# A change to a kernel

A Trainium2 kernel in raw Bass. Each change is traced through the code before it is run; then its result is given, and at the end why.

## The inputs

From the reference program:

~~~python
D_MODEL = 1024
BATCH = 1
SEQ = 512
DEPTH = 2
DEC_BATCH = 8
DEC_SEQ = 16
PAST_LEN = 256
CHUNK = 64
EPS = 1e-6
N_EVEN = (DEPTH + 1) // 2
N_ODD = DEPTH // 2
A_HEADS = 4
A_DK = 128
A_DV = 128
A_KW = A_HEADS * A_DK
A_VW = A_HEADS * A_DV
B_HEADS = 4
B_DK = 128
B_DV = 128
B_KW = B_HEADS * B_DK
B_VW = B_HEADS * B_DV
ROPE_BASE = 10000.0
IN0_WIDTH = 2 * A_KW + 2 * A_VW + 2 * B_KW + 2 * B_VW
MIX_WIDTH = A_VW + B_VW
C_HEADS = 4
C_INNER = 2 * D_MODEL
C_DH = C_INNER // C_HEADS
C_CONV = 4
C_BLOCK = 4
C_NBLK = C_INNER // C_BLOCK
D_FF = -(-8 * D_MODEL // (3 * 256)) * 256
kernel_name = 'hybrid_hgrn2_retnet_mlstm_stream_step'
_drawn_inputs = setup_inputs
def setup_inputs(seed: int = 0) -> dict:
    key = jax.random.key(seed)
    ks = iter(jax.random.split(key, 48))
    f32 = jnp.float32
    nrm = lambda shape, scale: scale * jax.random.normal(next(ks), shape, f32)
    gain = lambda shape: 1.0 + 0.05 * jax.random.normal(next(ks), shape, f32)
    return {
        'x_prompt': nrm((BATCH, SEQ, D_MODEL), 1.0),
        'x_sample': nrm((DEC_BATCH, DEC_SEQ, D_MODEL), 1.0),
        'state_hgrn': nrm((N_EVEN, DEC_BATCH, A_HEADS, A_DK, A_DV), 0.5),
        'state_ret': nrm((N_EVEN, DEC_BATCH, B_HEADS, B_DK, B_DV), 0.5),
        'state_mlstm_c': nrm((N_ODD, DEC_BATCH, C_HEADS, C_DH, C_DH), 0.1),
        'state_mlstm_n': nrm((N_ODD, DEC_BATCH, C_HEADS, C_DH), 0.1),
        'state_mlstm_m': nrm((N_ODD, DEC_BATCH, C_HEADS), 1.0),
        'state_conv': nrm((N_ODD, DEC_BATCH, C_CONV - 1, C_INNER), 1.0),
        'norm_mix': gain((DEPTH, D_MODEL)),
        'norm_ffn': gain((DEPTH, D_MODEL)),
        'norm_final': gain((D_MODEL,)),
        'w_in0': nrm((N_EVEN, D_MODEL, IN0_WIDTH), D_MODEL ** -0.5),
        'lb_logits': nrm((N_EVEN + 1, A_KW), 0.5),
        'hgrn_norm': gain((N_EVEN, A_DV)),
        'ret_norm': gain((N_EVEN, B_DV)),
        'w_out0': nrm((N_EVEN, MIX_WIDTH, D_MODEL), MIX_WIDTH ** -0.5),
        'w_up1': nrm((N_ODD, D_MODEL, 2 * C_INNER), D_MODEL ** -0.5),
        'conv_w': nrm((N_ODD, C_CONV, C_INNER), C_CONV ** -0.5),
        'conv_b': nrm((N_ODD, C_INNER), 0.02),
        'w_q1': nrm((N_ODD, C_NBLK, C_BLOCK, C_BLOCK), C_BLOCK ** -0.5),
        'w_k1': nrm((N_ODD, C_NBLK, C_BLOCK, C_BLOCK), C_BLOCK ** -0.5),
        'w_v1': nrm((N_ODD, C_NBLK, C_BLOCK, C_BLOCK), C_BLOCK ** -0.5),
        'w_ig': nrm((N_ODD, 3 * C_INNER, C_HEADS), (3 * C_INNER) ** -0.5),
        'b_ig': nrm((N_ODD, C_HEADS), 0.1),
        'w_fg': nrm((N_ODD, 3 * C_INNER, C_HEADS), (3 * C_INNER) ** -0.5),
        'b_fg': jnp.linspace(3.0, 6.0, C_HEADS, dtype=f32)[None, :] + nrm((N_ODD, C_HEADS), 0.1),
        'mlstm_norm': gain((N_ODD, C_DH)),
        'mlstm_skip': gain((N_ODD, C_INNER)),
        'w_down1': nrm((N_ODD, C_INNER, D_MODEL), C_INNER ** -0.5),
        'w_ffn_gate': nrm((DEPTH, D_MODEL, D_FF), D_MODEL ** -0.5),
        'w_ffn_up': nrm((DEPTH, D_MODEL, D_FF), D_MODEL ** -0.5),
        'w_ffn_down': nrm((DEPTH, D_FF, D_MODEL), D_FF ** -0.5),
    }
def setup_inputs(seed=0):
    import zlib
    import numpy as np
    out = dict(_drawn_inputs(seed))
    spreads = {}
    factors = {'mlstm_norm': 2.968, 'mlstm_skip': 4.634}
    for name, (base, spread) in spreads.items():
        noise = np.random.default_rng([zlib.crc32(name.encode()), seed]).standard_normal(out[name].shape)
        drawn = base * np.exp(spread * noise) if base else spread * noise
        out[name] = __import__('jax').numpy.asarray(drawn.astype(out[name].dtype))
    for name, factor in factors.items():
        out[name] = (out[name] * factor).astype(out[name].dtype)
    return out
~~~

## The kernel

This version passes the check below. Parts that the changes do not touch are left out, as marked.

~~~python
from contextlib import ExitStack
import concourse.bass as bass
from concourse import mybir
F32 = mybir.dt.float32
F32R = mybir.dt.float32r
U8 = mybir.dt.uint8
ACT = mybir.ActivationFunctionType
ALU = mybir.AluOpType
P = 128
D = 1024
SEQ, NB, TS = 512, 8, 16
NP = SEQ // P
T = SEQ + NB * TS
HT = T // 2
KD = D // P
H = 4
FF_PARTS = (16, 6)
CI = 16
KH = 4
DH = KH * P
NCONV = 4
GW = 32
XS = NCONV - 1 + TS
XW = NCONV - 1 + SEQ + NB * XS
# ... lines 25 to 31 left out
FF_UNITS = sum(2 * f + 8 * (2 if f > 8 else 1) for f in FF_PARTS)
U_FF0 = U_OUT0 + 8
U_UP1 = U_FF0 + FF_UNITS
U_DN1 = U_UP1 + 32
U_FF1 = U_DN1 + 16
N_UNITS = U_FF1 + FF_UNITS
PAR = {}
# ... lines 39 to 44 left out
CON = {}
# ... lines 46 to 51 left out
class Steps:
    def __init__(self, sem, names, base=0):
        self.sem, self.names, self.n, self.base = sem, {x: i + 1 for i, x in enumerate(names)}, len(names), base
    def at(self, name, r=0):
        return r * self.n + self.base + self.names[name]
    def rounds(self, r):
        return r * self.n + self.base
def trunk(nc, io):
    ctx = ExitStack()
    with ctx:
        sem = lambda name: ctx.enter_context(nc.semaphore(name))
        top = [16512]
        def sb(name, shape, dt=F32, at=None):
            n = mybir.dt.size(dt)
            for x in shape[1:]:
                n *= x
            n = (n + 31) // 32 * 32
            if at is None:
                off = top[0]
                top[0] += n
            else:
                off = at[0]
                at[0] += n
            assert top[0] <= 229312, (name, top[0])
            return nc.alloc_sbuf_tensor_at(name, shape, dt, offset=off)
        xT = sb("xT", [P, KD, T])
        at_h = top[0]
# ... lines 79 to 81 left out
        wraw = [sb(f"wraw{s}", [P, KD, P]) for s in range(2)]
        whi, wlo = zip(*[(sb(f"whi{s}", [P, KD, P], F32R), sb(f"wlo{s}", [P, KD, P], F32R)) for s in range(2)])
        at_a = top[0]
        ah = sb("ah", [P, CI, T], F32R)
        top[0] = at_a + CI * XW * 4
        al = sb("al", [P, CI, T], F32R)
# ... lines 88 to 127 left out
        psd = [ctx.enter_context(nc.psum_tensor(f"psd{s}", [P, 2, 512], F32)) for s in range(2)]
        psm = ctx.enter_context(nc.psum_tensor("psm", [P, 4, 512], F32))
        w_loaded = [sem(f"w_loaded{s}") for s in range(2)]
        w_taken = sem("w_taken")
        w_high = sem("w_high")
        w_split = sem("w_split")
        pe_unit = sem("pe_unit")
        evac = [sem(f"evac{s}") for s in range(2)]
# ... lines 136 to 145 left out
        def pe_dense(pe, n, g, hi, lo, k0=0, nk=8, first=True, last=True, ready=None, between=None,
                     ks=None, more=False, ready_high=None):
            ks = list(range(nk)) if ks is None else ks
            (nc_, ne), (gc, ge) = n, g
            slot, pair = nc_ % 2, gc % 2
            pe.wait_ge(w_split, nc_ + 2 * ne + 1)
            if first and not (isinstance(ge, int) and gc + 2 * ge < 2):
                pe.wait_ge(evac[pair], gc // 2 + ge)
            for k in ks:
                if ready_high is not None:
                    pe.wait_ge(*ready_high(k))
                elif ready is not None:
                    pe.wait_ge(*ready(k))
                x0, x1 = halves(hi, k0 + k)
                l0, l1 = halves(lo, k0 + k)
                wh, wl = whi[slot][:, k, :], wlo[slot][:, k, :]
                o0, o1 = psd[pair][:, 0, 0:HT], psd[pair][:, 1, 0:HT]
                st, en = first and k == ks[0], last and not more and k == ks[-1]
                pe.matmul(o0, wh, x0, start=st, stop=False)
                pe.matmul(o1, wh, x1, start=st, stop=False)
                if ready_high is not None:
                    pe.wait_ge(*ready(k))
                pe.matmul(o0, wh, l0, start=False, stop=False)
                pe.matmul(o1, wh, l1, start=False, stop=False)
                pe.matmul(o0, wl, x0, start=False, stop=en)
                mm = pe.matmul(o1, wl, x1, start=False, stop=en)
                if k == nk // 2 - 1 and between is not None:
                    between()
            if not more:
                mm.then_inc(pe_unit, 1)
        class Norm:
# ... lines 177 to 205 left out
            def begin(self, v):
                v.memset(nacc[:], 0.0).then_inc(self.acc_done, 1)
            def add(self, v, k, s):
                if isinstance(k, int) and k == KD - 1:
                    return
                v.wait_ge(self.sq_done, k + 1)
                v.wait_ge(self.acc_done, k + 1)
                v.tensor_tensor(nacc[:], nacc[:], sq[s][:], ALU.add).then_inc(self.acc_done, 1)
# ... lines 214 to 240 left out
            def ready(self, k):
                return self.lo_done[k % 2], k // 2 + 1
            def pe(self, p):
# ... lines 244 to 250 left out
                last = sq[(KD - 1) % 2]
# ... lines 252 to 261 left out
        G_DN1 = G_UP1 + 32
# ... lines 263 to 271 left out
        norm3 = Norm("n3", PAR["ffn"] + 8, G_N3, U_FF1, lambda k: left(G_DN1 + k))
# ... lines 273 to 390 left out
        def in0_unit(pe, h, j, between=None, **ready):
# ... lines 392 to 598 left out
        kept = sem("kept")
        x1, h1, r1 = [16512], [at_h], [at_m]
        xp = sb("xp", [P, CI, XW], at=[at_a])
        xc = sb("xc", [P, CI, T], at=[at_a + CI * XW * 4])
        qkp = sb("mqk", [P, 2, KH, T], at=h1)
        tv = sb("mtv", [P, 2, NP + 1, DH], at=h1)
        qT, kT, ktok, vtok = qkp[:, 0], qkp[:, 1], tv[:, 0], tv[:, 1]
# ... lines 606 to 623 left out
        cst = sb("cst", [P, CI, NB, NCONV - 1], at=r2)
        cpo = sb("cpo", [P, CI, NCONV - 1], at=r2)
        gt = sb("gt", [P, CI, 8], at=r2)
        gC = sb("gC", [P, CI, GW], at=r2)
        gX = sb("gX", [P, CI, GW], at=r2)
        gsel = sb("gsel", [P, GW], at=r2)
        wgx = sb("wgx", [P, 3, CI, 4, 8], at=r2)
        assert r2[0] <= 229312, r2[0]
# ... lines 632 to 634 left out
        assert x1[0] <= at_h
        r3, x3, q3 = [r1[0]], [16512], [at_w]
        Cp = sb("Cp", [P, KH, DH], at=r3)
        ztp = sb("ztp", [P, KH, SEQ], at=x3)
        blk = [sb(f"blk{s}", [P, 3, P], at=x3) for s in range(2)]
        zts = sb("zts", [P, KH, T - SEQ], at=x3)
        em = sb("em", [P, T], at=x3)
        rs = sb("rs", [P, T], at=x3)
        assert x3[0] <= at_h
        Cs = {x: sb(f"Cs{x}", [P, NB // 2, DH], at=q3) for x in "ABC"}
# ... lines 645 to 651 stand in the diff
        qz = sb("qz", [P, 2, KH, P], at=r3)
        rt = sb("rt", [P, KH, P], at=r3)
        sqs = sb("sqs", [P, KH, P], at=r3)
        xs = sb("xs", [P, KH, P], at=r3)
        assert r3[0] <= 229312, r3[0]
        flat = lambda p: p.rearrange("p a c -> p (a c)")
        pD = [flat(psd[s][:, :, :]) for s in range(2)]
        pM = [flat(psm[:, 2 * s:2 * s + 2, :]) for s in range(2)]
        B = [psd[0][:, 0, :], psd[0][:, 1, :], psd[1][:, 0, :], psd[1][:, 1, :]]
        U = [B[2], B[3], bank[2], bank[3]]
        off_at = lambda c: T + P * sum(NP - 1 - i for i in range(c))
        tiles5 = range(NP + 1)
# ... lines 664 to 669 stand in the diff
                self.pad = sem("m_pad")
                self.conv = sem("m_conv")
                self.xc = sem("m_xc")
                self.zsil = sem("m_zsil")
# ... lines 674 to 677 left out
                self.gS = Steps(sem("m_gS"), ["pre", "abs", "exp", "ln", "E", "W", "a"])
# ... lines 679 to 681 left out
                self.P = Steps(sem("m_P"), [(x, k) for k in kts for x in ("qk", "v", "tk")]
                               + ["rM", "rW", "rE", "sc", "off"] + [("num", f) for f in kts] + ["den"]
# ... lines 684 to 687 left out
                self.V = Steps(sem("m_V"), [(x, k) for k in kts for x in ("v", "x")]
# ... lines 689 to 691 left out
                               + [x for u in units for x in ({0: ["qn", "nsd"], 1: ["nP", "nS", "dmax", "dmaxS"],
                                  3: [("xc", k) for k in kts]}.get(u, [])
                                  + [("C", u, j) for j in kts])])
                self.S = Steps(sem("m_S"), [(x, k) for k in kts for x in ("k", "x", "q", "tk")]
                               + ["em", "exp"] + [("off", i) for i in range(NOFF)] + ["qz0", "qz1"]
                               + [("num", f) for f in kts] + ["dn", "dnS", "D", "DS", ("Cp", 0)]
                               + [("sq", k) for k in kts] + [("Cp", 1), ("Cp", 2), "lnv", "rs", ("Cp", 3), "rt"])
                self.G = Steps(sem("m_G"), [("h", k) for k in range(1, KH)] + [("s", k) for k in range(1, KH)] + ["sD"])
                self.PT = Steps(sem("m_PT"), ["tok", "sumS", "varS"])
                self.VT = Steps(sem("m_VT"), [("ln", k) for k in kts] + [("sk", 0), ("sk", 1), "xcS", ("sk", 2), ("sk", 3)]
                                + [("lnS", k) for k in kts] + [("skS", k) for k in kts])
                self.ST = Steps(sem("m_ST"), ["numS", "sqS", "lnvS", "rsS"] + [("hi", k) for k in kts] + ["hiS"])
                self.GT = Steps(sem("m_GT"), [("z", k) for k in kts] + [("lo", k) for k in kts] + ["zS", "loS"])
                self.B = sem("m_B")
                self.X = sem("m_X")
                self.qz0 = sem("m_qz0")
                self.cin = {x: sem(f"m_cin{x}") for x in "ABCDEF"}
# ... lines 709 to 720 stand in the diff
                dst = xp[:, bass.ds(2 * i + s, 1), :].rearrange("p a c -> p (a c)")
                src = psd[g % 2]
                a.activation(dst[:, NCONV - 1:NCONV - 1 + HT], src[:, 0, 0:HT], ACT.Copy)
                a.activation(dst[:, NCONV - 1 + HT:NCONV - 1 + SEQ], src[:, 1, 0:SEQ - HT], ACT.Copy)
                a.activation(streams(dst, NCONV - 1, TS), src[:, 1, SEQ - HT:HT].rearrange("p (b c) -> p b c", c=TS),
                             ACT.Copy).then_inc(evac[g % 2], 1)
            def silu_x(self, a, ft, s):
                a.wait_ge(self.conv, 4 * ft + 4)
                a.activation(xc[:, bass.ds(ft, 1), :].rearrange("p a c -> p (a c)"), cv[s][:], ACT.Silu)\
                    .then_inc(self.xc, 1)
            def conv_tile(self, v, ft, s, later):
                g = G_UP1 + s
                if later:
                    v.wait_ge(self.xc, ft - 1)
                v.wait_ge(evac[g % 2], g // 2 + (ft - s) // 2 + 1 if isinstance(ft, int) else g // 2 + self.i + 1)
                src = xp[:, bass.ds(ft, 1), :].rearrange("p a c -> p (a c)")
                out = (cv[s][:, 0:SEQ], cv[s][:, SEQ:T].rearrange("p (b c) -> p b c", c=TS))
                for tap in range(NCONV):
                    w = par[:, bass.ds(PAR["convw"] + CI * tap + ft, 1)]
                    part = (src[:, tap:tap + SEQ], streams(src, tap, TS))
                    if tap:
                        v.wait_ge(self.conv, 4 * ft + tap)
                    for n in range(2):
# ... lines 744 to 746 left out
                        else:
                            ins = v.scalar_tensor_tensor(out[n], part[n], w, out[n], ALU.mult, ALU.add)
                    ins.then_inc(self.conv, 1)
            def act(self, a):
                a.wait_ge(norm2.v_done, KD)
                a.dma_start(io["x_kept"], xT[:]).then_inc(kept, 16)
# ... lines 753 to 756 left out
                a.dma_start(cst[:], io["conv"]).then_inc(self.w_in, 16)
                a.dma_start(wqkv[:], io["wqkv"]).then_inc(self.w_in, 16)
                a.dma_start(wgx[:], io["wgx"]).then_inc(self.w_in, 16)
                a.dma_start(gsm[:], io["gsm"]).then_inc(self.w_in, 16)
                a.dma_start(nS[:], io["st_n"]).then_inc(self.w_in, 16)
                for s in range(2):
                    self.evac_x(a, 0, s)
                    if s:
                        self.silu_x(a, 0, 0)
                with a.Fori(1, CI // 2) as i:
# ... lines 767 to 773 stand in the diff
                    if not (isinstance(i, int) and i == 0):
                        a.wait_ge(self.zst[s], 16 * i)
                    a.activation(two(zb[s][:]), psd[g % 2][:, :, 0:HT], ACT.Silu).then_inc(evac[g % 2], 1)
                    a.wait_ge(evac[g % 2], g // 2 + i + 1)
                    a.dma_start(io["z_kept"][bass.ds(2 * i + s, 1)].rearrange("a p c -> p (a c)"), zb[s][:])\
# ... lines 779 to 784 stand in the diff
                P_, V_, S_ = self.gP, self.gV, self.gS
                ln_exp_set(a)
                a.wait_ge(P_.sem, P_.at("gate"))
                a.activation(pre[:], pM[0][:, 0:T], ACT.Copy).then_inc(S_.sem, 1)
# ... lines 789 to 822 left out
            def fold(self, v):
# ... lines 824 to 837 left out
                for dst, xs in ((gC, (0, 1)), (gX, (2,))):
                    for x in xs:
                        for o in range(4):
                            w = wqkv[:, x, :, o:o + 1].broadcast_to([P, CI, 8])
                            first = x == xs[0] and o == 0
# ... lines 843 to 845 left out
            def vec(self, v):
# ... lines 847 to 861 left out
                first = lambda r: st(r)[:, :, 0:1]
# ... lines 863 to 952 left out
                    pe.wait_ge(V_.sem, V_.at(("C", NB - 1, KH - 1), h - 1))
# ... lines 954 to 980 left out
                pe.wait_ge(self.V.sem, self.V.at(("C", NB - 1, KH - 1), h))
# ... lines 982 to 989 left out
            def pe_tail_var(self, pe, h):
                pe.wait_ge(self.ST.sem, self.ST.at("sqS", h))
                for k in range(KH):
                    pe.matmul(bank[2][:, P:2 * P], ones, sqs[:, k, :], start=(k == 0), stop=False)
                pe.matmul(bank[2][:, P:2 * P], ones, att[:, SEQ:T], start=False, stop=True).then_inc(self.PT.sem, 1)
# ... lines 995 to 1013 left out
                    pe.wait_ge(*((V_.sem, V_.at(("C", u - 1, j), h)) if u else (S_.sem, S_.at(("num", j), h))))
                    pe.matmul(U[j], ktok[32 * j:32 * (j + 1), NP, tt(k)], vm[par_][32 * j:32 * (j + 1), :], start=True,
                              stop=True).then_inc(P_.sem, 1)
            def pe_head(self, pe, h):
# ... lines 1018 to 1043 left out
                off = (bank[0][:, 0:3 * P], bank[1][:, 0:2 * P], bank[0][:, 3 * P:4 * P])
# ... lines 1045 to 1057 left out
                pe.wait_ge(S_.sem, S_.at(("off", NOFF - 1), h))
                part = [att[:, off_at(c):off_at(c + 1)] for c in range(NP - 1)]
# ... lines 1060 to 1068 left out
                pe.wait_ge(S_.sem, S_.at("qz1", h))
# ... lines 1070 to 1080 left out
                        pe.wait_ge(V_.sem, V_.at(("xc", KH - 1), h))
# ... lines 1082 to 1088 left out
                pe.wait_ge(V_.sem, V_.at("qn", h))
# ... lines 1090 to 1105 left out
                    pe.wait_ge(S_.sem, S_.at(("Cp", k - 2), h))
# ... lines 1107 to 1119 left out
            def vec_head(self, v, h):
# ... lines 1121 to 1167 left out
                if h:
                    self.vec_skip_s(v, h - 1)
                for u in range(NB):
                    self.vec_beside(v, h, u)
# ... lines 1172 to 1178 stand in the diff
                ns = nS[:, h, :, :]
                if u == 0:
                    v.tensor_tensor(rt[:].rearrange("p k (b c) -> p k b c", c=TS),
                                    qT[:, :, SEQ:T].rearrange("p k (b c) -> p k b c", c=TS),
                                    ns.unsqueeze(3).broadcast_to([P, KH, NB, TS]), ALU.mult).then_inc(V_.sem, 1)
                    v.wait_ge(V_.sem, V_.at("qn", h))
                    v.tensor_tensor(ns, ns, dec[:, NP:NP + NB].unsqueeze(1).broadcast_to([P, KH, NB]), ALU.mult)\
                        .then_inc(V_.sem, 1)
                elif u == 1:
# ... lines 1188 to 1190 left out
                    v.tensor_tensor(ns, ns, bank[0][:, 2 * P:2 * P + KH * NB].rearrange("p (k b) -> p k b", b=NB), ALU.add)\
                        .then_inc(V_.sem, 1)
                    for c0, c1 in ((0, SEQ), (SEQ, T)):
                        v.scalar_tensor_tensor(att[:, c0:c1], em[:, c0:c1], LARGE, att[:, c0:c1], ALU.min, ALU.max)\
# ... lines 1195 to 1206 left out
            def vec_skip(self, v, h, ks):
                for k in ks:
                    ft = KH * h + k
                    v.wait_ge(self.VT.sem, self.VT.at(("ln", k), h))
                    v.scalar_tensor_tensor(xc[:, ft, 0:SEQ], xc[:, ft, 0:SEQ], par[:, PAR["skip"] + ft:PAR["skip"] + ft + 1],
                                           hb[:, ft, 0:SEQ], ALU.mult, ALU.add).then_inc(self.VT.sem, 1)
            def vec_center_s(self, v, h):
                hs = hb[:, KH * h:KH * (h + 1), SEQ:T]
                v.wait_ge(self.PT.sem, self.PT.at("sumS", h))
                v.scalar_tensor_tensor(hs, bank[2][:, 0:P].unsqueeze(1).broadcast_to([P, KH, P]), -1.0 / DH, hs, ALU.mult,
                                       ALU.add).then_inc(self.VT.sem, 1)
            def vec_skip_s(self, v, h):
                v.wait_ge(self.ST.sem, self.ST.at("rsS", h))
                for k in range(KH):
                    hk = hb[:, KH * h + k, SEQ:T]
                    v.scalar_tensor_tensor(hk, hk, par[:, PAR["mnorm"] + k:PAR["mnorm"] + k + 1], rs[:, SEQ:T], ALU.mult,
                                           ALU.mult).then_inc(self.VT.sem, 1)
                for k in range(KH):
                    ft = KH * h + k
                    v.wait_ge(self.VT.sem, self.VT.at(("lnS", k), h))
                    v.scalar_tensor_tensor(xc[:, ft, SEQ:T], xc[:, ft, SEQ:T], par[:, PAR["skip"] + ft:PAR["skip"] + ft + 1],
                                           hb[:, ft, SEQ:T], ALU.mult, ALU.add).then_inc(self.VT.sem, 1)
            def vec_tail(self, v, h):
                self.vec_ln(v, h)
# ... lines 1231 to 1237 stand in the diff
                    .then_inc(self.X, 1)
            def act_head(self, a, h):
                P_, V_, S_ = self.P, self.V, self.S
                for k in range(KH):
                    a.wait_ge(P_.sem, P_.at(("qk", k), h))
                    if h and k == 0:
                        a.wait_ge(self.cst["F"], 16 * h)
                    a.activation(kT[:, k, 0:SEQ], B[1], ACT.Copy).then_inc(S_.sem, 1)
                    a.activation(qkp[:, :, k, SEQ:T], bank[0][:, 0:2 * P].rearrange("p (a c) -> p a c", c=P), ACT.Copy)\
                        .then_inc(S_.sem, 1)
                    a.activation(qT[:, k, 0:SEQ], B[0], ACT.Copy).then_inc(S_.sem, 1)
# ... lines 1249 to 1253 left out
                    a.activation(ktok[:, 0:NP, tt(k)], B[3].rearrange("p (t c) -> p t c", c=P), ACT.Copy)\
# ... lines 1255 to 1263 left out
                a.wait_ge(P_.sem, P_.at("off", h))
# ... lines 1265 to 1298 left out
                    a.wait_ge(V_.sem, V_.at(("xc", k), h))
# ... lines 1300 to 1309 left out
                a.wait_ge(P_.sem, P_.at("R", h))
                a.activation(rt[:].rearrange("p k c -> p (k c)"), B[1], ACT.Copy).then_inc(S_.sem, 1)
            def act_num_s(self, a, h):
                a.wait_ge(self.PT.sem, self.PT.at("tok", h))
                a.activation(hb[:, KH * h:KH * (h + 1), SEQ:T], bank[1].rearrange("p (k c) -> p k c", c=P), ACT.Copy)\
                    .then_inc(self.ST.sem, 1)
            def act_sq_s(self, a, h):
                a.wait_ge(self.VT.sem, self.VT.at("xcS", h))
                a.activation(sqs[:], hb[:, KH * h:KH * (h + 1), SEQ:T], ACT.Square).then_inc(self.ST.sem, 1)
            def act_rs_s(self, a, h):
                a.wait_ge(self.PT.sem, self.PT.at("varS", h))
                a.activation(rs[:, SEQ:T], bank[2][:, P:2 * P], ACT.Ln, bias=tiny[:], scale=1.0 / DH)\
                    .then_inc(self.ST.sem, 1)
                a.wait_ge(self.ST.sem, self.ST.at("lnvS", h))
                a.activation(rs[:, SEQ:T], rs[:, SEQ:T], ACT.Exp, scale=-0.5).then_inc(self.ST.sem, 1)
            def act_hi(self, a, h):
                for k in range(KH):
                    a.wait_ge(self.GT.sem, self.GT.at(("z", k), h))
                    a.activation(ah[:, KH * h + k, 0:SEQ], xc[:, KH * h + k, 0:SEQ], ACT.Copy).then_inc(self.ST.sem, 1)
            def act_hi_s(self, a, h):
                a.wait_ge(self.GT.sem, self.GT.at("zS", h))
                a.activation(ah[:, KH * h:KH * (h + 1), SEQ:T], xc[:, KH * h:KH * (h + 1), SEQ:T], ACT.Copy)\
                    .then_inc(self.ST.sem, 1)
# ... lines 1333 to 1341 stand in the diff
                    pool.wait_ge(self.gV.sem, self.gV.n)
                    self.blocks(pool, 0, 0)
                    self.blocks(pool, 0, 1)
                self.blocks(pool, h, 2)
# ... lines 1346 to 1354 left out
                if h:
                    self.pool_sample(pool, h - 1)
                one = kT[:, 0, 0:SEQ]
                for k in range(1, KH):
# ... lines 1359 to 1361 left out
                    pool.tensor_tensor(one, hb[:, KH * h, 0:SEQ] if k == 1 else one, hb[:, KH * h + k, 0:SEQ], ALU.add)\
                        .then_inc(G_.sem, 1)
                for k in range(1, KH):
                    pool.wait_ge(S_.sem, S_.at(("sq", k), h))
                    if k > 1:
                        pool.wait_ge(G_.sem, G_.at(("s", k - 1), h))
                    pool.tensor_tensor(one, one, kT[:, k, 0:SEQ], ALU.add).then_inc(G_.sem, 1)
                pool.wait_ge(G_.sem, G_.at(("s", KH - 1), h))
# ... lines 1370 to 1380 stand in the diff
                    pool.wait_ge(self.ST.sem, self.ST.at(("hi", k), h))
                    pool.tensor_tensor(al[:, ft, 0:SEQ], xc[:, ft, 0:SEQ], ah[:, ft, 0:SEQ].bitcast(F32), ALU.subtract)\
                        .then_inc(self.GT.sem, 1)
            def pool_sample(self, pool, h):
                part = lambda x: x[:, KH * h:KH * (h + 1), SEQ:T]
                pool.wait_ge(self.VT.sem, self.VT.at(("skS", KH - 1), h))
                pool.tensor_tensor(part(xc), part(xc), zts[:], ALU.mult).then_inc(self.GT.sem, 1)
                pool.wait_ge(self.ST.sem, self.ST.at("hiS", h))
                pool.tensor_tensor(part(al), part(xc), part(ah).bitcast(F32), ALU.subtract).then_inc(self.GT.sem, 1)
            def sp(self, sp):
                P_, V_, S_ = self.P, self.V, self.S
                sp.wait_ge(self.gS.sem, self.gS.n)
                sp.wait_ge(self.gV.sem, self.gV.n)
                def part(x, h, u):
                    o, k = self.unit(u)
                    return x[NB * h:NB * (h + 1)].rearrange("(j o) p k c -> o k p j c", o=2)[o, k]
                def load(h, u):
                    s, n = self.home(h, u)
                    if n:
                        sp.wait_ge(self.cst[s], 16 * n)
                    sp.dma_start(Cs[s][:], part(io["st_c"], h, u)).then_inc(self.cin[s], 16)
                def store(h, u):
# ... lines 1403 to 1408 stand in the diff
                    load(0, u)
                sp.wait_ge(self.outs, 48)
# ... lines 1411 to 1464 stand in the diff
                norm.begin(v)
            def tile(i, s):
                v.wait_ge(pe_unit, units[0] + units[1] * (2 * i + s + 1))
                x = xT[:, bass.ds(2 * i + s, 1), :].rearrange("p a (c d) -> p (a c) d", c=2)
                v.tensor_tensor(x, x, psd[(g0 + s) % 2][:, :, 0:HT], ALU.add).then_inc(evac[(g0 + s) % 2], 1)
                if norm is not None:
                    norm.add(v, 2 * i + s, s)
            with v.Fori(0, KD // 2 - 1) as i:
                for s in range(2):
                    tile(i, s)
            for s in range(2):
                tile(KD // 2 - 1, s)
        def pe_down(pe, u0, g0, nu, nk, ready, ready_at):
            for j in range(2):
                for q in range(nu):
                    pe_dense(pe, (u0 + nu * j + q, 0), (g0 + j, 0), ah, al, k0=q * KD, nk=nk, first=q == 0,
                             last=q == nu - 1,
                             ready=(lambda k: (ready, ready_at + q * KD + k)) if j == 0 and ready is not None else None)
            with pe.Fori(1, KD // 2) as i:
                for j in range(2):
                    for q in range(nu):
                        pe_dense(pe, (u0 + nu * j + q, nu * i), (g0 + j, i), ah, al, k0=q * KD, nk=nk, first=q == 0,
                                 last=q == nu - 1)
        class FeedForward:
# ... lines 1489 to 1524 left out
            def pe(self, pe):
                for f, before, u, g, nu in self.parts():
                    for j in range(4):
                        pe_dense(pe, (u + j, 0), (g + j, 0), xh, xl,
                                 ready=self.norm.ready if before == 0 and j == 0 else None,
# ... lines 1530 to 1538 left out
        def _(sp):
            def x_part(n):
                sp.dma_start(xT[:, 2 * n:2 * n + 2, :], io["x"][:, 2 * n:2 * n + 2, :]).then_inc(x_in[n], 16)
            x_part(0)
            first = CON["ident"]
            sp.dma_start(con[:, 0:first], io["con"][:, 0:first]).then_inc(con_in, 16)
            sp.dma_start(par[:], io["par"]).then_inc(con_in, 16)
            for n in range(1, KD // 2):
                x_part(n)
            for s in range(2):
                sp.dma_start(wraw[s][:], io["w"][s]).then_inc(w_loaded[s], 16)
            sp.dma_start(con[:, first:], io["con"][:, first:]).then_inc(con_all, 16)
            def stream(u0, u1):
                with sp.Fori(u0 // 2, u1 // 2) as i:
                    for s in range(2):
                        sp.wait_ge(w_split, 2 * i + s - 1)
                        sp.dma_start(wraw[s][:], io["w"][bass.ds(2 * i + s, 1)].rearrange("a p k c -> p (a k) c"))\
                            .then_inc(w_loaded[s], 16)
            stream(2, U_FF0 + FF_UNITS)
            stream(U_UP1, U_DN1)
            mlstm.sp(sp)
            stream(U_DN1 + 2, N_UNITS)
            for k in range(KD):
                sp.wait_ge(normf.v_done, k + 1)
                sp.dma_start(io["yT"][:, k, :], ntmp[k % 2][:]).then_inc(y_stored[k % 2], 16)
            for s in range(2):
                sp.wait_ge(y_stored[s], 16 * KD // 2)
        @block.gpsimd
        def _(pool):
            def split(n, s, i, later):
                pool.wait_ge(w_loaded[s], 16 * i + 16)
                if later:
                    pool.wait_ge(pe_unit, n - 1)
                pool.sem_inc(w_taken, 1)
                pool.tensor_copy(whi[s][:], wraw[s][:]).then_inc(w_high, 1)
                pool.wait_ge(w_high, n + 1)
                pool.tensor_tensor(wlo[s][:], wraw[s][:], whi[s][:].bitcast(F32), ALU.subtract).then_inc(w_split, 1)
            for s in range(2):
                split(s, s, 0, False)
            def splits(u0, u1):
                with pool.Fori(u0 // 2, u1 // 2) as i:
                    for s in range(2):
                        split(2 * i + s, s, i, True)
            norm0.pool(pool)
            splits(2, U_FF0 + 2)
            norm1.pool(pool)
            splits(U_FF0 + 2, U_UP1 + 2)
            norm2.pool(pool)
# ... lines 1587 to 1598 stand in the diff
        @block.scalar
        def _(a):
            def load_head(h):
                if not (isinstance(h, int) and h == 0):
                    a.wait_ge(a_out, 16 * (2 * h))
                    a.wait_ge(b_out, 16 * (2 * h))
                a.dma_start(asmp[:], io["st_hgrn"][bass.ds(h, 1)].rearrange("a p b v -> p (a b) v")).then_inc(a_in, 16)
                a.dma_start(bsmp[:], io["st_ret"][bass.ds(h, 1)].rearrange("a p b v -> p (a b) v")).then_inc(b_in, 16)
                a.dma_start(dret[:], io["dret"][bass.ds(h, 1)].rearrange("a p b v -> p (a b) v")).then_inc(b_in, 16)
                a.dma_start(win[:], io["win"][bass.ds(h, 1)].rearrange("a p b v -> p (a b) v")).then_inc(b_in, 16)
            def store_a(h):
                a.wait_ge(aV.sem, aV.at("Sa1", h))
                a.dma_start(io["hgrn_p"][bass.ds(h, 1)].rearrange("a p v -> p (a v)"), ast[:]).then_inc(a_out, 16)
                a.dma_start(io["hgrn_s"][bass.ds(h, 1)].rearrange("a p b v -> p (a b) v"), asmp[:]).then_inc(a_out, 16)
            def store_b(h):
                a.wait_ge(bV.sem, bV.at("Sa1", h))
                a.dma_start(io["ret_p"][bass.ds(h, 1)].rearrange("a p v -> p (a v)"), bst[:]).then_inc(b_out, 16)
                a.dma_start(io["ret_s"][bass.ds(h, 1)].rearrange("a p b v -> p (a b) v"), bsmp[:]).then_inc(b_out, 16)
# ... lines 1617 to 1683 left out
        def _(v):
# ... lines 1685 to 1723 left out
            def low(n0, n1):
                for n in range(n0, n1):
                    k = MIX_ORDER[n]
                    v.wait_ge(mh, n + 1)
                    v.tensor_tensor(xl[:, k, :], mix[:, k, :], xh[:, k, :].bitcast(F32), ALU.subtract).then_inc(ml, 1)
# ... lines 1729 to 1735 left out
            b_vec_mix(v, H - 1)
            low(7, 8)
            vec_residual(v, (U_OUT0, 1), G_OUT0, norm1)
            norm1.vec(v)
# ... lines 1740 to 1747 stand in the diff
        @block.tensor
        def _(pe):
            pe.wait_ge(con_in, 16 * 2)
            norm0.pe(pe)
            def head(h, prev):
# ... lines 1753 to 1763 left out
                else:
                    in0_unit(pe, h, 0, ready=norm0.ready, ready_high=norm0.ready_high)
# ... lines 1766 to 1786 left out
            def out0(j, ks, first=False, more=True):
                pe_dense(pe, (U_OUT0 + j, 0), (G_OUT0 + j, 0), xh, xl, ready=lambda k: (ml, MIX_ORDER.index(k) + 1),
                         ks=ks, first=first, more=more)
# ... lines 1790 to 1807 left out
            for j in range(2):
                out0(j, [7], more=False)
            with pe.Fori(1, 4) as i:
                for s in range(2):
                    pe_dense(pe, (U_OUT0 + s, i), (G_OUT0 + s, i), xh, xl)
            norm1.pe(pe)
            ffn0.pe(pe)
            norm2.pe(pe)
            mlstm.pe(pe)
            mlstm.pe_tail_tok(pe, H - 1)
# ... lines 1818 to 1828 stand in the diff
                for j in range(2):
                    for q in range(2):
                        pe_dense(pe, (U_DN1 + 2 * j + q, 2 * i), (G_DN1 + j, i), ah, al, k0=q * KD, first=q == 0,
                                 last=q == 1)
            norm3.pe(pe)
# ... lines 1834 to 1883 left out
def _arrays(a):
# ... lines 1885 to 1899 left out
        out, at = [], 0
# ... lines 1901 to 1924 left out
    more = {"wgx": wgx, "wqkv": wqkv, "gsm": gsm, "st_n": st_n, "st_c": st_c, "conv": conv}
    return more | {"x": x.T.reshape(KD, P, T).transpose(1, 0, 2), "w": w, "par": par,
            "st_hgrn": a["state_hgrn"][0].transpose(1, 2, 0, 3), "st_ret": a["state_ret"][0].transpose(1, 2, 0, 3)}
_OUT = {"yT": (P, KD, T), "hgrn_p": (H, P, P), "hgrn_s": (H, P, NB, P), "ret_p": (H, P, P), "ret_s": (H, P, NB, P),
        "c_p": (H, P, KH, DH), "c_s": (H * NB, P, KH, DH), "n_p": (P, H, KH), "n_s": (P, H, KH, NB),
        "m_out": (H, 1 + NB), "conv_p": (P, CI, NCONV - 1), "conv_s": (P, CI, NB, NCONV - 1)}
_KEPT = {"x_kept": (P, KD, T), "z_kept": (CI, P, T)}
def kernel(**inputs):
# ... lines 1933 to 1938 left out
    io = {n: nc.dram_tensor(n, x.shape, F32, kind="ExternalInput").ap() for n, x in arrays.items()}
    io |= {n: nc.dram_tensor(n, s, F32, kind="ExternalOutput").ap() for n, s in _OUT.items()}
    io |= {n: nc.dram_tensor(n, s, F32, kind="Internal").ap() for n, s in _KEPT.items()}
# ... lines 1942 to 1954 left out
~~~

## The check

Each version is built for the chip and then run in the instruction-level simulator with its race detector on. The run must end, and the outputs must be finite and agree with the reference within bounds. A version can fail by a data race, a semaphore race, a deadlock, NaN or inf, wrong values, a read of memory that it has not written, or a refusal by the build. The simulator fills memory that was never written with NaN and refuses most reads of bytes that still belong to an earlier tile.

## Change 1, to the kernel above

~~~diff
--- before.py
+++ after.py
@@ -645,7 +645,11 @@
         assert q3[0] <= at_w + 6 * KD * P * 4
         Cs["D"], Cs["E"] = Cp, ztp
         Cs["F"] = sb("CsF", [P, NB // 2, DH], at=[at_h])
-        HOME = "DEABCFAB"
+        HOME = ["DEABCFAB"] * (H - 1) + ["DECABFEC"]
+        USES = "".join(HOME)
+        qz3 = [at_h + KH * P * 4 * 4]
+        ztl = [sb("ztl0", [P, SEQ], at=qz3)] + [kT[:, k, 0:SEQ] for k in range(1, KH)]
+        assert qz3[0] <= at_h + KH * T * 4
         NOFF = NP * (NP - 1) // 2
         att = sb("att", [P, T + NOFF * P], at=r3)
         vm = [sb(f"vm{s}", [P, DH], at=r3) for s in range(2)]
@@ -664,6 +668,7 @@
         def streams(ap, c0, w):
             return ap[:, NCONV - 1 + SEQ:XW].rearrange("p (b c) -> p b c", c=XS)[:, :, c0:c0 + w]
         Z_FIRST = 10
+        XE = 3
         class MLstm:
             def __init__(self):
                 self.w_in = sem("m_w_in")
@@ -709,12 +714,12 @@
                 self.cst = {x: sem(f"m_cst{x}") for x in "ABCDEF"}
                 self.zin = sem("m_zin")
                 self.cpst = sem("m_cpst")
-                self.w_free = sem("m_w_free")
+                self.ZL = sem("m_ZL")
             def unit(self, u):
                 return u // KH, u % KH
             def home(self, h, u):
-                x = HOME[u]
-                return x, HOME.count(x) * h + HOME[:u].count(x)
+                x = HOME[h][u]
+                return x, USES[:NB * h + u].count(x)
             def evac_x(self, a, i, s):
                 g = G_UP1 + s
                 a.wait_ge(pe_unit, U_UP1 + 2 * i + s + 1)
@@ -767,7 +772,6 @@
                     for s in range(2):
                         self.evac_x(a, i, s)
                         self.silu_x(a, 2 * i + s - 1, (s + 1) % 2)
-                self.silu_x(a, CI - 1, 1)
                 def gate_tile(i, s):
                     g = G_UP1 + CI + s
                     a.wait_ge(pe_unit, U_UP1 + CI + 2 * i + s + 1)
@@ -779,6 +783,7 @@
                         .then_inc(self.zst[s], 16)
                 for s in range(2):
                     gate_tile(0, s)
+                self.silu_x(a, CI - 1, 1)
                 with a.Fori(1, Z_FIRST // 2) as i:
                     for s in range(2):
                         gate_tile(i, s)
@@ -1172,7 +1177,7 @@
                     o, k = self.unit(u)
                     for j in range(KH):
                         v.wait_ge(P_.sem, P_.at(("su", u, j), h))
-                        C, b = Cs[HOME[u]][:, j, :], NP + 2 * j + o
+                        C, b = Cs[HOME[h][u]][:, j, :], NP + 2 * j + o
                         v.scalar_tensor_tensor(C, C, dec[:, b:b + 1], U[j], ALU.mult, ALU.add).then_inc(V_.sem, 1)
             def vec_beside(self, v, h, u):
                 P_, V_, S_ = self.P, self.V, self.S
@@ -1231,7 +1236,16 @@
                 self.vec_skip(v, h, (0, 1))
                 self.vec_center_s(v, h)
                 self.vec_skip(v, h, (2, 3))
+                v.wait_ge(w_high, U_DN1 + 2)
+                v.wait_ge(w_split, U_DN1 + 1)
+                v.tensor_tensor(wlo[1][:], wraw[1][:], whi[1][:].bitcast(F32), ALU.subtract).then_inc(w_split, 1)
                 self.vec_skip_s(v, h)
+                part = lambda x: x[:, KH * h:KH * (h + 1), SEQ:T]
+                v.wait_ge(self.VT.sem, self.VT.at(("skS", KH - 1), h))
+                v.wait_ge(self.zin, 32 * h + 16 * (KH + 1))
+                v.tensor_tensor(part(xc), part(xc), zts[:], ALU.mult).then_inc(self.ZL, 1)
+                v.wait_ge(self.ST.sem, self.ST.at("hiS", h))
+                v.tensor_tensor(part(al), part(xc), part(ah).bitcast(F32), ALU.subtract).then_inc(self.ZL, 1)
             def act_streams(self, a, h):
                 x = xp[:, KH * h:KH * (h + 1), NCONV - 1 + SEQ:XW].rearrange("p k (b c) -> p k b c", c=XS)
                 a.activation(xs[:].rearrange("p k (b c) -> p k b c", c=TS), x[:, :, :, NCONV - 1:XS], ACT.Copy)\
@@ -1333,9 +1347,15 @@
             def act_tail(self, a, h):
                 self.act_num_s(a, h)
                 self.act_sq_s(a, h)
+                a.wait_ge(self.cst["C"], 16 * USES.count("C"))
+                a.wait_ge(w_loaded[1], 16 * (U_DN1 // 2) + 16)
+                a.wait_ge(w_high, U_DN1 + 1)
+                a.activation(whi[1][:], wraw[1][:], ACT.Copy).then_inc(w_high, 1)
                 self.act_rs_s(a, h)
                 self.act_hi(a, h)
-                self.act_hi_s(a, h)
+                a.wait_ge(self.ZL, 1)
+                a.activation(ah[:, KH * h:KH * (h + 1), SEQ:T], xc[:, KH * h:KH * (h + 1), SEQ:T], ACT.Copy)\
+                    .then_inc(self.ST.sem, 1)
             def pool_head(self, pool, h):
                 S_, G_ = self.S, self.G
                 if h == 0:
@@ -1370,11 +1390,11 @@
                 pool.wait_ge(S_.sem, S_.at("D", h))
                 pool.tensor_tensor(one, one, att[:, 0:SEQ], ALU.add).then_inc(G_.sem, 1)
             def pool_z(self, pool, h, ks):
-                pool.wait_ge(self.zin, 32 * (h + 1))
+                pool.wait_ge(self.zin, 32 * (h + 1) if h < H - 1 else 32 * h + 16 * (KH + 1))
                 for k in ks:
                     x = xc[:, KH * h + k, 0:SEQ]
                     pool.wait_ge(self.VT.sem, self.VT.at(("sk", k), h))
-                    pool.tensor_tensor(x, x, ztp[:, k, :], ALU.mult).then_inc(self.GT.sem, 1)
+                    pool.tensor_tensor(x, x, ztp[:, k, :] if h < H - 1 else ztl[k][:], ALU.mult).then_inc(self.GT.sem, 1)
             def pool_lo(self, pool, h):
                 for k in range(KH):
                     ft = KH * h + k
@@ -1403,6 +1423,13 @@
                     s, n = self.home(h, u)
                     sp.wait_ge(V_.sem, V_.at(("C", u, KH - 1), h))
                     sp.dma_start(part(io["c_s"], h, u), Cs[s][:]).then_inc(self.cst[s], 16)
+                def z_load(z, c0, c1, h):
+                    sp.dma_start(z, io["z_kept"][KH * h:KH * (h + 1), :, c0:c1].rearrange("k p c -> p k c"))\
+                        .then_inc(self.zin, 16)
+                def c_load(h):
+                    sp.wait_ge(S_.sem, S_.at(("Cp", KH - 1), h))
+                    sp.dma_start(io["c_p"][h:h + 1].rearrange("a p k c -> p (a k) c"), Cp[:]).then_inc(self.cpst, 16)
+                at_home = lambda h, x: HOME[h].index(x)
                 sp.wait_ge(w_split, U_DN1)
                 sp.wait_ge(pe_unit, U_DN1)
                 for u in (1, 2, 3, 4):
@@ -1411,54 +1438,76 @@
                 for s in range(2):
                     sp.wait_ge(self.zst[s], 16 * CI // 2)
                 load(0, 0)
-                for h in range(H):
-                    more = h < H - 1
+                for h in range(H - 1):
                     sp.wait_ge(P_.sem, P_.at("off", h))
                     sp.wait_ge(S_.sem, S_.at("qz1", h))
                     sp.wait_ge(V_.sem, V_.at("qn", h))
                     load(h, 5)
                     for u in range(3):
                         store(h, u)
-                    sp.wait_ge(self.cst["E"], 16 * (h + 1))
-                    sp.dma_start(ztp[:], io["z_kept"][KH * h:KH * (h + 1), :, 0:SEQ].rearrange("k p c -> p k c"))\
-                        .then_inc(self.zin, 16)
                     load(h, 6)
                     store(h, 3)
                     load(h, 7)
+                    sp.wait_ge(self.cst["E"], 16 * (h + 1))
+                    z_load(ztp[:], 0, SEQ, h)
                     store(h, 4)
                     if h:
                         sp.wait_ge(self.GT.sem, self.GT.at("zS", h - 1))
-                    sp.dma_start(zts[:], io["z_kept"][KH * h:KH * (h + 1), :, SEQ:T].rearrange("k p c -> p k c"))\
-                        .then_inc(self.zin, 16)
+                    z_load(zts[:], SEQ, T, h)
                     store(h, 5)
-                    if more:
-                        load(h + 1, 4)
+                    load(h + 1, at_home(h + 1, "C"))
                     store(h, 6)
                     store(h, 7)
-                    if more:
-                        load(h + 1, 2)
-                    sp.wait_ge(S_.sem, S_.at(("Cp", KH - 1), h))
-                    sp.dma_start(io["c_p"][h:h + 1].rearrange("a p k c -> p (a k) c"), Cp[:]).then_inc(self.cpst, 16)
-                    if more:
-                        load(h + 1, 3)
-                        sp.wait_ge(self.cpst, 16 * (h + 1))
-                        load(h + 1, 0)
-                        sp.wait_ge(self.GT.sem, self.GT.at(("z", KH - 1), h))
-                        load(h + 1, 1)
-                for s in "CAB":
-                    sp.wait_ge(self.cst[s], 16 * HOME.count(s) * H)
-                    if s == "A":
-                        for u in range(2):
-                            sp.dma_start(wraw[u][:], io["w"][U_DN1 + u]).then_inc(w_loaded[u], 16)
-                    if s == "B":
-                        sp.sem_inc(self.w_free, 1)
-                for s in "DEF":
-                    sp.wait_ge(self.cst[s], 16 * HOME.count(s) * H)
-                sp.wait_ge(self.zin, 32 * H)
+                    load(h + 1, at_home(h + 1, "A"))
+                    c_load(h)
+                    load(h + 1, at_home(h + 1, "B"))
+                    sp.wait_ge(self.cpst, 16 * (h + 1))
+                    load(h + 1, 0)
+                    sp.wait_ge(self.GT.sem, self.GT.at(("z", KH - 1), h))
+                    load(h + 1, 1)
+                self.sp_last(sp, load, store, z_load, c_load)
+            def sp_last(self, sp, load, store, z_load, c_load):
+                h = H - 1
+                P_, V_, S_ = self.P, self.V, self.S
+                stored = lambda x: sp.wait_ge(self.cst[x], 16 * USES.count(x))
+                def weights(n):
+                    sp.dma_start(wraw[n % 2][:], io["w"][n]).then_inc(w_loaded[n % 2], 16)
+                sp.wait_ge(P_.sem, P_.at("off", h))
+                sp.wait_ge(S_.sem, S_.at("qz1", h))
+                sp.wait_ge(V_.sem, V_.at("qn", h))
+                load(h, 5)
+                store(h, 0)
+                store(h, 1)
+                store(h, 2)
+                load(h, 6)
+                store(h, 3)
+                load(h, 7)
+                store(h, 4)
+                stored("A")
+                weights(U_DN1)
+                weights(U_DN1 + 1)
+                sp.wait_ge(self.GT.sem, self.GT.at("zS", h - 1))
+                z_load(zts[:], SEQ, T, h)
+                store(h, 5)
+                sp.wait_ge(self.G.sem, self.G.at(("s", KH - 1), h))
+                for k in range(KH):
+                    sp.dma_start(ztl[k][:], io["z_kept"][KH * h + k, :, 0:SEQ]).then_inc(self.zin, 16)
+                store(h, 6)
+                store(h, 7)
+                stored("E")
+                sp.dma_start(xT[:, 0:XE, :], io["x_kept"][:, 0:XE, :]).then_inc(kept, 16)
+                c_load(h)
+                for u in range(2):
+                    sp.wait_ge(w_split, U_DN1 + 1 + u)
+                    weights(U_DN1 + 2 + u)
+                for s in "DFABC":
+                    stored(s)
+                sp.wait_ge(self.zin, 32 * (H - 1) + 16 * (KH + 1))
                 sp.wait_ge(self.cpst, 16 * H)
-                sp.wait_ge(self.GT.sem, self.GT.rounds(H))
-                sp.wait_ge(self.PT.sem, self.PT.at("varS", H - 1))
-                sp.dma_start(xT[:], io["x_kept"]).then_inc(kept, 16)
+                sp.wait_ge(self.ZL, 2)
+                sp.wait_ge(self.GT.sem, self.GT.at(("lo", KH - 1), h))
+                sp.wait_ge(self.PT.sem, self.PT.at("varS", h))
+                sp.dma_start(xT[:, XE:KD, :], io["x_kept"][:, XE:KD, :]).then_inc(kept, 16)
         mlstm = MLstm()
         def vec_residual(v, units, g0, norm=None):
             if norm is not None:
@@ -1587,12 +1636,11 @@
             splits(U_UP1 + 2, U_DN1)
             for h in range(H):
                 mlstm.pool_head(pool, h)
+            pool.wait_ge(mlstm.cst["B"], 16 * USES.count("B"))
+            split(U_DN1, 0, U_DN1 // 2, True)
             mlstm.pool_z(pool, H - 1, range(KH))
-            pool.wait_ge(mlstm.w_free, 1)
-            split(U_DN1, 0, U_DN1 // 2, True)
             mlstm.pool_lo(pool, H - 1)
-            split(U_DN1 + 1, 1, U_DN1 // 2, True)
-            mlstm.pool_sample(pool, H - 1)
+            pool.wait_ge(w_split, U_DN1 + 2)
             splits(U_DN1 + 2, U_FF1 + 2)
             norm3.pool(pool)
             splits(U_FF1 + 2, N_UNITS)
@@ -1740,8 +1788,14 @@
             ffn0.vec(v)
             norm2.vec(v)
             mlstm.vec(v)
-            v.wait_ge(kept, 32)
-            vec_residual(v, (U_DN1, 2), G_DN1, norm3)
+            v.wait_ge(mlstm.cpst, 16 * H)
+            norm3.begin(v)
+            for k in range(KD):
+                v.wait_ge(pe_unit, U_DN1 + 2 * (k + 1))
+                v.wait_ge(kept, 32 if k < XE else 48)
+                x = xT[:, k, :].rearrange("p (c d) -> p c d", c=2)
+                v.tensor_tensor(x, x, psd[(G_DN1 + k) % 2][:, :, 0:HT], ALU.add).then_inc(evac[(G_DN1 + k) % 2], 1)
+                norm3.add(v, k, k % 2)
             norm3.vec(v)
             ffn1.vec(v)
             normf.vec(v)
@@ -1818,11 +1872,14 @@
             mlstm.pe_tail_sum(pe, H - 1)
             pe.wait_ge(mlstm.GT.sem, mlstm.GT.rounds(H - 1))
             pe.wait_ge(mlstm.ST.sem, mlstm.ST.rounds(H - 1))
-            pe_dense(pe, (U_DN1, 0), (G_DN1, 0), ah, al, last=False, between=lambda: mlstm.pe_tail_var(pe, H - 1))
+            pe_dense(pe, (U_DN1, 0), (G_DN1, 0), ah, al, last=False, more=True, ks=range(2))
+            mlstm.pe_tail_var(pe, H - 1)
+            pe_dense(pe, (U_DN1, 0), (G_DN1, 0), ah, al, first=False, last=False, ks=range(2, KD))
             pe_dense(pe, (U_DN1 + 1, 0), (G_DN1, 0), ah, al, k0=KD, first=False, more=True, ks=range(KD // 2))
             pe.wait_ge(mlstm.ST.sem, mlstm.ST.rounds(H))
+            pe.wait_ge(mlstm.GT.sem, mlstm.GT.at(("lo", KH - 1), H - 1))
             pe_dense(pe, (U_DN1 + 1, 0), (G_DN1, 0), ah, al, k0=KD, first=False, ks=range(KD // 2, KD),
-                     ready=lambda k: (mlstm.GT.sem, mlstm.GT.rounds(H)))
+                     ready=lambda k: (mlstm.ZL, 2))
             for q in range(2):
                 pe_dense(pe, (U_DN1 + 2 + q, 0), (G_DN1 + 1, 0), ah, al, k0=q * KD, first=q == 0, last=q == 1)
             with pe.Fori(1, KD // 2) as i:
~~~

### Trace

1. The hunks in order:
   - `HOME` becomes a list per head, with `USES` joined from it. `ztl` is new: one 2048 B tile at `at_h+8192`, plus `kT[:,1..3,0:SEQ]`. `XE = 3`.
   - `w_free` is dropped and `ZL` is new. `home` counts over `USES`.
   - `silu_x(CI-1,1)` moves after `gate_tile(0,s)`.
   - `vec_head` and `home` index `HOME[h]`.
   - `vec_tail` makes `wlo[1]` and the sample gating. `act_tail` makes `whi[1]` and the last `ah`.
   - `pool_z` reads `ztl` in the last head.
   - SP gets `sp_last`: early weights, and `x_kept` reloaded in two parts on `kept`.
   - Pool splits only unit `U_DN1` itself and then waits `w_split`.
   - The vector residual is unrolled, with waits on `kept` of 32 and 48.
   - PE splits unit `U_DN1` into ks 0-1 and 2-7 around `pe_tail_var`.

2. `USES` is "DEABCFAB" three times and then "DECABFEC". The counts are A 7, B 7, C 5, D 4, E 5, F 4. For head 3, unit 6 (E) gets n=4 and waits `cst["E"]` at 64; `store(3,1)` is issued before it. Unit 7 (C) gets n=4, and `store(3,2)` is before it. The preloads for head 3 use `at_home`: C is unit 2 (n=3), A is unit 3 (n=6), B is unit 4 (n=6). Each follows the store that fills its count. For heads 1 and 2 the same calls give 4, 2, 3 as before. No slot load waits on a later store.

3. Does `ztl0` hit live bytes? `CsF` is 4*512*4 = 8192 B at `at_h`. `ztl0` runs from 8192 to 10240, and KH*T*4 = 10240, so the assert holds exactly. It covers `qT[:,3,128:640]`. The load of F over the rest of `qT` is already allowed after `P off`, `S qz1` and `V qn`, and the `ztl0` load comes later on SP. `kT[:,1..3]` is last read by the Pool `("s",k)` adds, and SP waits `self.G.at(("s", KH - 1), h)`. `kT[:,0]`, still in use as `one`, is avoided. Closed.

4. `zin`: three heads give 96, then `zts` and four `ztl` loads give 176. Pool, Vector and SP all wait 32*3+16*5 = 176, the full total, so partial fills cannot mislead them. The `zts` load waits `zS` of head 2, raised by `pool_sample(2)` inside `pool_head(3)`.

5. Weights over A, B, C: each wraw, whi, wlo is 4096 B and each Cs is 8192 B. In allocation order A is wraw0/1, B is whi0/wlo0, C is whi1/wlo1 (taking `at_w` as the start of wraw0; its line is left out). SP waits `stored("A")`, Pool waits `cst["B"]`, ACT waits `cst["C"]` at 80; Vector follows ACT by `w_high, U_DN1 + 2`. Each new writer has its wait.

6. Do the two-engine counters mix? `w_high`: Pool raises it to U_DN1+1, and ACT waits that before raising it to +2. `w_split`: Pool +1, then Vector waits +1 and raises +2, then `pool.wait_ge(w_split, U_DN1 + 2)` precedes the next split. SP reloads wraw[0] after +1 and wraw[1] after +2. Each increment is ordered after the previous one.

7. Is there a cycle in the tail?
   - Pool's split needs `cst["B"]` and `w_loaded[0]`, both SP work not blocked by Pool.
   - PE ks 0-1 needs that split, then `sqS`, which ACT raises after Vector's `xcS`.
   - ACT's `whi[1]` precedes `act_rs_s`; Vector's `wlo[1]` waits on `whi[1]`, and Vector's `vec_skip_s` waits `rsS`, which needs only PE's `varS`.
   - `hiS` needs `ZL` 1, and the second `ZL` needs `hiS`. PE's final ks 4-7 wait `ST.rounds(H)`, `lo` and `ZL` 2.

   No cycle appears in these lines.

8. `w_taken`: the removed `split(U_DN1 + 1, 1, ...)` also did `pool.sem_inc(w_taken, 1)`, and nothing printed replaces it. From there on `w_taken` is one short. Its waiters, if any, are in lines left out (the Norm class takes a unit number), so this is an open hang risk and is not decided.

9. PE flags: ks 0-1 has `first=True`, so start on k=0, with `more=True` and no increment. ks 2-7 has `first=False` and increments `pe_unit`. `pe_tail_var` writes `bank[2]`, outside psd[1]. One increment per unit remains.

10. `silu_x(CI-1,1)` later: `gate_tile(0,s)` needs only the PE units and writes `zb`. Whether `zb` shares bytes with `cv` is left out. No printed wait needs `xc` at 16 before that point.

11. First part of x: 3*640*4 = 7680 B at 16512, inside the 8192 B of `ztp`/E. `stored("E")` waits 80. Head 3 does not read `ztp` as z. Closed for the write. `norm3.begin` waits `cpst` 64; where `nacc` and `sq` lie is left out.

12. `kept`: ACT's store of x gives 16. SP then issues `xT[:, 0:XE, :]` with `.then_inc(kept, 16)`, and later `xT[:, XE:KD, :]` with `.then_inc(kept, 16)`. Vector waits `32 if k < XE else 48`. Can 32 come from a mixture? Between the two loads SP waits `S Cp`, `w_split`, `cst` for D, F, A, B and C, `zin`, `cpst`, `ZL`, `GT` and `PT`. None of these is `kept`, and none depends on Vector's wait at 32, which comes after `ZL` 2. Nothing orders the completion of the first part before the issue of the second.

13. The Trainium skill's page on DMA states that two DMAs in flight on one semaphore can let an intermediate wait pass before the earlier has landed, and that completion is not FIFO per issuing engine. Here 16 plus partial counts of both loads can reach 32, with xT tiles 0-2 not all landed when Vector adds to them. The previous version had one reload and waited for its full total of 32. In real timing the first load is issued much earlier and would normally have finished, so values may still come out right, but the wait can be met by different increments.

14. Weighing: the wait `kept >= 32` with two unordered DMA increments is visible on printed lines and would be found by a race detector whatever the timing. The missing `w_taken` increment could hang later but rests on unseen lines. Everything else closed or was left open for lack of lines. The forecast is a semaphore race on `kept`, with some chance that the detector accepts it because of the long gap.

Verdict before the run: it fails with a semaphore race (chance of passing: 32 in 100).

### Result

The version failed with a data race.

~~~text
RaceCondition: Single-core race (core 0)
WRITE(wraw0_52) without proper synchronization with prior op READ(wraw0_52) which is Pool instruction #414, but this WRITE is only synchronized with Pool instructions through #413. The current op is SDMA packets on HWDGE queue of SP (qSPDynamicHW) engines 0,1,2,3,4,5,6,7,8,9,10,11,12,13,14,15 (#232 on engine 0).
Prior Instruction I-858 :  PL TensorCopy out=[dt.float32r@whi0_54_set:[[1024, 128], [1, 1024]]] in=[dt.float32@wraw0_52_set:[[1024, 128], [1, 1024]]]  update:S[w_high]++1
Current Instruction I-442 :  SP DMACopy out=[dt.float32@wraw0_52_set:[[1024, 128], [1, 1024]], R64[SP_bcreg0_lo:SP_bcreg0_hi]] in=[dt.float32@w_set:R[SP_tmp_440][[1024, 128], [1, 1024]], R64[SP_bcreg0_lo:SP_bcreg0_hi]] queue=qSPDynamicHW mode=Copy oob_is_err=True cce_op=AluOpType.bypass single_packet=False ant_dge_precooked=True  update:S[w_loaded0]+=16
~~~

## Trying a fix

The message sets SP's write of `wraw0` (I-442, queue entry #232) against Pool's read in `tensor_copy`, Pool #414; the write is ordered only after #413. Its source is register-addressed, as in `stream`. The change makes `sp_last` load units `U_DN1+2` and `U_DN1+3`, yet `stream(U_DN1 + 2, N_UNITS)` still follows. It loads `U_DN1+2` again behind `w_split >= U_DN1+1`, already met, while Pool splits the first copy. Each unit needs one load, so the stream must start at `U_DN1+4`; waiting more would leave `w_loaded` one unit ahead. The same bookkeeping slip is step 8's: handing `U_DN1+1` to ACT and Vector lost one `w_taken`; Pool restores it. Separately, the first x load must land before the second is issued (steps 12 and 13), so SP waits on `kept`.

~~~diff
--- before.py
+++ after.py
@@ -1508,4 +1508,5 @@
                 sp.wait_ge(self.GT.sem, self.GT.at(("lo", KH - 1), h))
                 sp.wait_ge(self.PT.sem, self.PT.at("varS", h))
+                sp.wait_ge(kept, 32)
                 sp.dma_start(xT[:, XE:KD, :], io["x_kept"][:, XE:KD, :]).then_inc(kept, 16)
         mlstm = MLstm()
@@ -1607,5 +1608,5 @@
             stream(U_UP1, U_DN1)
             mlstm.sp(sp)
-            stream(U_DN1 + 2, N_UNITS)
+            stream(U_DN1 + 4, N_UNITS)
             for k in range(KD):
                 sp.wait_ge(normf.v_done, k + 1)
@@ -1642,4 +1643,5 @@
             mlstm.pool_lo(pool, H - 1)
             pool.wait_ge(w_split, U_DN1 + 2)
+            pool.sem_inc(w_taken, 1)
             splits(U_DN1 + 2, U_FF1 + 2)
             norm3.pool(pool)
~~~

Units `U_DN1+2` and `U_DN1+3` are now loaded once, and the stream's first load waits `w_split >= U_DN1+3`, after Pool's reads of that slot. `w_loaded` matches the unit number again. `w_taken` regains its old total, and the SP wait of 32 counts only the ACT store and the first x load, so it adds no cycle. The remaining risk is an overlap or wait on left-out lines in the tail that the early stop hid. Chance of passing: 73 in 100.

The patched version passed the check.

The run confirms that starting the stream at `U_DN1 + 4` cures the duplicate load, with no part of the change given up; the patched version was not run on a chip. The `w_taken` and `kept` hunks were not tested alone, and any waiters on `w_taken` stand on left-out lines. The first x load "must land" overstates: SP's `sp.wait_ge(self.cpst, 16 * H)` already orders it, so a chip does not need `sp.wait_ge(kept, 32)`.

## Why change 1 failed

The rule is in the code: one load per unit, after the slot's previous reader. Before the change, `mlstm.sp` loaded only U_DN1 and U_DN1+1, so the stream continued exactly, and its first wait, U_DN1+1, covered that slot's latest reader. With the duplicate, Pool's `w_loaded` wait for U_DN1+4 no longer proves that its load landed, so a chip could read stale weights (not run).

The trace in hindsight. No step visited the join between `mlstm.sp(sp)` and `stream(U_DN1 + 2, N_UNITS)`. Step 6 came closest: "SP reloads wraw[0] after +1 and wraw[1] after +2. Each increment is ordered after the previous one." It covered only the loads in `sp_last` and never asked who loads those units next. Listing the units SP loads, in order, gives U_DN1, +1, +2, +3, +2, +3, from printed lines. Step 5's "Each new writer has its wait" likewise stopped short of the stream.

Steps 12 to 14 took the shared `kept` as the first failure, but the check stopped on `wraw0`. They passed over one order, so step 12's "Nothing orders the completion of the first part before the issue of the second" is false, and so is step 13's claim that partial counts of both loads can make up 32 too early. `c_load(h)` follows the first x load on SP's queue, and SP waits for `cpst` in full before the second. By the Trainium skill's page on DMA, a semaphore increment lands only after every earlier write from its engine. Both copies have 128 partitions outermost and so use all 16 engines, which leaves the wait of 32 sound on a chip (not run).

Step 8 rightly left the short `w_taken` open. The patched version restores it and waits on `kept` as well, so its pass does not show whether the check would have objected to either.

To carry over. When a change loads streamed units earlier, list every unit the loader issues across the join with the unchanged loop that follows. Each must be loaded once, and the loop's first wait must cover the slot's latest reader.
